# A change to a kernel

A Trainium2 kernel in Tile for eight cores. Each change is traced through the code before it is run; then its result is given, and at the end why.

## The inputs

From the reference program:

~~~python
D_MODEL = 1024
BATCH = 1
SEQ = 256
DEPTH = 2
HEAD_DIM = 64
RET_HEADS = 4
RET_DIM = RET_HEADS * HEAD_DIM
SSD_HEADS = 8
SSD_HEAD_DIM = 64
SSD_INNER = SSD_HEADS * SSD_HEAD_DIM
SSD_GROUPS = 2
SSD_STATE = 64
SSD_CONV = 4
SSD_CONV_DIM = SSD_INNER + 2 * SSD_GROUPS * SSD_STATE
SB_HEADS = 4
SB_DIM = SB_HEADS * HEAD_DIM
D_MIX = RET_DIM + SSD_INNER + SB_DIM
IN_SPLITS = (RET_DIM, RET_DIM, RET_DIM, RET_DIM, SSD_INNER, SSD_CONV_DIM, SSD_HEADS, SB_DIM, SB_DIM, SB_DIM)
D_IN = 4 * RET_DIM + SSD_INNER + SSD_CONV_DIM + SSD_HEADS + 3 * SB_DIM
CHUNK = 128
Q_BLOCK = 128
D_FF = 3584
N_EXPERTS = 8
TOP_K = 2
ROPE_BASE = 10000.0
EPS = 1e-6
N_DENSE = (DEPTH + 1) // 2
N_MOE = DEPTH // 2
kernel_name = 'hybrid_retention_ssd_stickbreaking_moe'
_drawn_inputs = setup_float32
def setup_float32(seed: int = 0) -> dict:
    key = jax.random.key(0)
    ks = jax.random.split(key, 20)
    f32 = jnp.float32
    nrm = lambda k, shape, fan: jax.random.normal(k, shape, f32) * (fan ** -0.5)
    gain = lambda k, shape: 1.0 + 0.02 * jax.random.normal(k, shape, f32)
    dt = jnp.exp(jax.random.uniform(ks[6], (DEPTH, SSD_HEADS), f32) * (math.log(0.1) - math.log(0.001)) + math.log(0.001))
    return {
        'x': jax.random.normal(ks[0], (BATCH, SEQ, D_MODEL), f32),
        'norm1_w': gain(ks[1], (DEPTH, D_MODEL)),
        'w_in': nrm(ks[2], (DEPTH, D_MODEL, D_IN), D_MODEL),
        'ret_norm_w': gain(ks[3], (DEPTH, RET_DIM)),
        'ssd_conv_w': nrm(ks[4], (DEPTH, SSD_CONV, SSD_CONV_DIM), SSD_CONV),
        'ssd_conv_b': 0.01 * jax.random.normal(ks[5], (DEPTH, SSD_CONV_DIM), f32),
        'ssd_dt_bias': dt + jnp.log(-jnp.expm1(-dt)),
        'ssd_a_log': jnp.log(jax.random.uniform(ks[7], (DEPTH, SSD_HEADS), f32, 1.0, 16.0)),
        'ssd_d': gain(ks[8], (DEPTH, SSD_HEADS)),
        'ssd_norm_w': gain(ks[9], (DEPTH, SSD_INNER)),
        'w_out': nrm(ks[10], (DEPTH, D_MIX, D_MODEL), D_MIX),
        'norm2_w': gain(ks[11], (DEPTH, D_MODEL)),
        'ffn_w_gate': nrm(ks[12], (N_DENSE, D_MODEL, D_FF), D_MODEL),
        'ffn_w_up': nrm(ks[13], (N_DENSE, D_MODEL, D_FF), D_MODEL),
        'ffn_w_down': nrm(ks[14], (N_DENSE, D_FF, D_MODEL), D_FF),
        'moe_router': nrm(ks[15], (N_MOE, D_MODEL, N_EXPERTS), D_MODEL),
        'moe_w_gate': nrm(ks[16], (N_MOE, N_EXPERTS, D_MODEL, D_FF), D_MODEL),
        'moe_w_up': nrm(ks[17], (N_MOE, N_EXPERTS, D_MODEL, D_FF), D_MODEL),
        'moe_w_down': nrm(ks[18], (N_MOE, N_EXPERTS, D_FF, D_MODEL), D_FF),
        'final_norm_w': gain(ks[19], (D_MODEL,)),
    }
def setup_float32(seed=0):
    import zlib
    import numpy as np
    out = dict(_drawn_inputs(seed))
    spreads = {}
    factors = {'ret_norm_w': 3.046, 'ssd_conv_b': 3.13, 'ssd_d': 3.156, 'final_norm_w': 2.837}
    for name, (base, spread) in spreads.items():
        noise = np.random.default_rng([zlib.crc32(name.encode()), seed]).standard_normal(out[name].shape)
        drawn = base * np.exp(spread * noise) if base else spread * noise
        out[name] = jnp.asarray(drawn.astype(out[name].dtype))
    for name, factor in factors.items():
        out[name] = (out[name] * factor).astype(out[name].dtype)
    return out
def setup_inputs():
    return {k: jnp.asarray(v).astype(jnp.bfloat16) for k, v in setup_float32(0).items()}
~~~

## The kernel

This version passes the check below. Parts that the changes do not touch are left out, as marked.

~~~python
import ml_dtypes
import numpy as np
import concourse.bass as bass
from concourse import mybir
AF = mybir.ActivationFunctionType
OP = mybir.AluOpType
AX = mybir.AxisListType
BF = mybir.dt.bfloat16
F32 = mybir.dt.float32
I32 = mybir.dt.int32
EIGHT = ("core_a", "core_b", "hbm")
EPS = 1e-6
NEG = -1e30
CAP = 128
NBUF = 14
EXPLN = "natural_log_exp_and_others"
SILU = "silu_and_others"
def input_shard_spec():
    return {
        "norm2_w": (None, EIGHT),
        "ret_norm_w": (None, ("core_a", "core_b")),
        "ssd_dt_bias": (None, EIGHT),
# ... lines 23 to 60 left out
def kernel(tc, ins, outs):
# ... lines 62 to 71 left out
    with tc.sbuf_pool(name="cst", bufs=1) as cst, tc.sbuf_pool(name="wbig", bufs=1) as wb, \
            tc.sbuf_pool(name="wk", bufs=1) as wk, tc.psum_pool(name="ps", bufs=1) as pp:
        TAGS = {"A": 4, "B": 2, "C": 1, "W": 1}
        cyc = [0]
        def ps(cols=512, dt=F32, tag=None):
            if tag is None:
                tag = "AAAABBC"[cyc[0] % 7]
                cyc[0] += 1
            return pp.tile([128, cols], dt, name="ps" + tag, tag=tag, bufs=TAGS[tag])
        def wt(shape, dt, name, tag=None, bufs=1):
            return wk.tile(shape, dt, name=name, tag=tag or name, bufs=bufs)
        def cs(shape, dt, name, tag=None):
            return cst.tile(shape, dt, name=name, tag=tag or name, bufs=1)
        def PRE(name):
            tc.keep_in_program_order(nc.scalar.preload_act_table_set(name))
# ... lines 87 to 96 left out
        WD = [[], []]
        trig = cs([128, 256], F32, "trig")
        half_ = 2312 * blk + 64 * hq
        def load_win(l):
            src = w_in[l].rearrange("(k p) e -> p k e", p=128)
            wa = wb.tile([128, 2, 8, 256], BF, name=f"wa_{l}", tag="wbuf", bufs=NBUF)
            wc = wb.tile([128, 4096], BF, name=f"wc_{l}", tag="wbuf", bufs=NBUF)
# ... lines 104 to 107 left out
            def ld(dst, src_):
                rec(e.dma_start(out=dst, in_=src_))
# ... lines 110 to 134 left out
        CV = ((64, 23, 64 * pid), (0, 23, 640 + 64 * grp), (0, 13, 512 + 64 * grp))
        for (c0, r0, off) in CV:
            nc.gpsimd.dma_start(out=st_[r0 + 8:r0 + 10, c0:c0 + 64], in_=cvb[:, bass.ds(off, 64)])
        W = [load_win(0)]
# ... lines 139 to 153 left out
        WOD = [[], []]
        def load_wout(l):
            wo = cs([128, 8, 128], BF, f"wo_{l}")
            s = ins["w_out"][l]
            WOD[l].append(nc.sync.dma_start(out=wo[64:128, :, :], in_=s[256:768, :].rearrange("(r p) d -> p r d", p=64)))
            WOD[l].append(nc.sync.dma_start(out=wo[0:64, 0:4, :], in_=s[0:256, :].rearrange("(r p) d -> p r d", p=64)))
            WOD[l].append(nc.sync.dma_start(out=wo[0:64, 4:8, :], in_=s[768:1024, :].rearrange("(r p) d -> p r d", p=64)))
            return wo
        def load_gu(tag, src, cols):
            t = wb.tile([128, 8, 512], BF, name=tag, tag="wbuf", bufs=NBUF)
            s = src.rearrange("(k p) f -> p k f", p=128)
            n = 1 if cols == 512 else 2
            for q in range(0, 8, n):
                PF.append(nc.sync.dma_start(out=t[:, q:q + n, 0:cols], in_=s[:, q:q + n, 0:cols]))
                if small:
                    small.pop(0)()
            return t
        def load_dn(src, rows):
            t = wb.tile([128, 4, 1024], BF, name="wd", tag="wbuf", bufs=NBUF)
            nf = rows // 128
            for q in range(nf):
                n = 512 if rows == 512 else 1024
                for c0 in range(0, 1024, n):
                    PF.append(nc.sync.dma_start(out=t[:, q, c0:c0 + n], in_=src[q * 128:(q + 1) * 128, c0:c0 + n]))
            if rows % 128:
                for h in range(2):
                    c_ = slice(h * 512, (h + 1) * 512)
                    PF.append(nc.sync.dma_start(out=t[h * 64:(h + 1) * 64, nf, c_], in_=src[nf * 128:rows, c_]))
            return t
        WO = [load_wout(0)]
# ... lines 184 to 196 left out
        PF = []
        FG = load_gu("wg", ins["ffn_w_gate"][0], 448)
        nc.sync.dma_start(out=FG[:, :, 448:512], in_=ins["ffn_w_up"][0].rearrange("(k p) f -> p k f", p=128)[:, :, 384:448])
        FU = load_gu("wu", ins["ffn_w_up"][0], 384)
        FD0 = len(PF)
        FD = load_dn(ins["ffn_w_down"][0], 448)
        FD1 = len(PF)
        WO.append(load_wout(1))
        MG, MU, MD = [], [], []
# ... lines 206 to 212 left out
        SYNC = mybir.DependencyInfo(mybir.DependencyClass.Sync, mybir.DependencyReason.DATA)
        nxt = [FD1 + 6]
        def gate(dmas, ins_):
            for d in dmas:
                tc.add_manual_dep(d.ins, ins_.ins.name, SYNC, reason="load window")
        def window(n, ins_):
            gate(PF[nxt[0]:nxt[0] + n], ins_)
            nxt[0] += n
# ... lines 221 to 223 left out
        def warm(n):
            for _ in range(n):
                i = nc.tensor.matmul(pw[:, 0:512], lhsT=identb, rhs=wmt[:], start=True, stop=True)
                tc.keep_in_program_order(i)
        def pow_rstd(out, in_):
            nc.scalar.activation(out, in_, AF.Ln, bias=epsb[0:out.shape[0], :])
            nc.scalar.activation(out, out, AF.Exp, scale=-0.5)
        def halves(x, n, tag):
            h = wt([128, 2, n], BF, tag)
            nc.vector.tensor_copy(h[:, 0, :], x)
            nc.vector.tensor_tensor(out=h[:, 1, :], in0=x, in1=h[:, 0, :], op=OP.subtract)
            return h
        def spread(p, h, col, c0):
            for q in range(2):
                nc.tensor.matmul(p[:, c0:c0 + 128], lhsT=h[:, q, col:col + 1].to_broadcast([128, 128]), rhs=identb, start=(q == 0), stop=(q == 1))
        def bcast(h, tag, ptag=None):
            p = ps(tag=ptag)
            for i in range(2):
                spread(p, h, i, i * 128)
            sb = wt([128, 256], F32, tag)
            nc.scalar.copy(sb[:], p[:, 0:256])
            return sb
# ... lines 246 to 252 left out
        def exchange(out_t, in_t, a2a=False):
            kw = {"rearrange": "R p S f -> S p R f"} if a2a else {"repeat": "R p f -> S p R f"}
            xn_[0] += 1
            with tc.collective(replica_groups=G8, shared_outs=[out_t], sems=1, stream=f"x{xn_[0]}") as cc:
                (r,) = cc.sems
                inc = cc.remote_dma_broadcast_einops(out_t, in_t, remote_sem=r, **kw)
                cc.wait_inc(r, inc, acquire=[out_t])
        def stats(gat, n, hs=(0, 1)):
            if n not in RS:
                RS[n] = (wt([128, 2], F32, f"ss{n}"), wt([128, 2], F32, f"rs{n}"))
            ss, rs = RS[n]
            v = gat[:, :, :, 128:130].bitcast(F32)
            c = slice(hs[0], hs[-1] + 1)
            nc.vector.tensor_reduce(out=ss[:, c], in_=v[:, c].rearrange("p b r o -> p b (r o)"), op=OP.add, axis=AX.X)
            pow_rstd(rs[:, c], ss[:, c])
            return rs
        RS = {}
        def ssq_pay(sq, scale_col, lo, hi, dst, ptag=None):
            p = ps(tag=ptag)
            for b in range(2):
                nc.tensor.matmul(p[:, b:b + 1], lhsT=sq[lo:hi, b * 128:(b + 1) * 128], rhs=scale_col[lo:hi, :], start=True, stop=True)
            return nc.scalar.copy(dst, p[:, 0:2])
# ... lines 275 to 280 left out
        xT0 = wt([128, 8, 260], BF, "xT0", "E2")
        with tc.manual_schedule(engines={mybir.EngineType.PE, mybir.EngineType.DVE, mybir.EngineType.Activation}):
            for _ in range(8):
                nc.tensor.matmul(pw[:, 0:512], lhsT=wmt[:, 0:128], rhs=wmt[:], start=True, stop=True)
# ... lines 285 to 317 left out
        def cmp(e, out, op, mul=1.0):
            e.tensor_scalar(out=out, in0=iota[:], scalar1=pidx[:, 0:1], scalar2=mul, op0=op, op1=OP.mult)
        nc.vector.tensor_copy(pidx[:], idb[:, 256:257])
        nc.vector.tensor_copy(iota[:], iotab)
        nc.vector.tensor_scalar(out=triu2b[:].rearrange("p (q t) -> p q t", q=2), in0=iota[:].rearrange("p (o t) -> p o t", o=1).to_broadcast([128, 2, 128]),
                                scalar1=pidx[:, 0:1], scalar2=None, op0=OP.is_ge)
        cmp(nc.vector, lowb[:], OP.is_lt)
        cmp(nc.vector, lnegb[:], OP.is_lt, NEG)
        kkh = cs([128, 64], BF, "kkh")
        nc.vector.tensor_tensor(out=kkh[:], in0=identb[:, 0:64], in1=identb[:, 64:128], op=OP.add)
        nc.gpsimd.tensor_scalar(out=kkm[:].rearrange("p (q t) -> p q t", q=2), in0=kkh[:].rearrange("p (o t) -> p o t", o=1).to_broadcast([128, 2, 64]),
                                scalar1=kscale, scalar2=None, op0=OP.mult)
        cmp(nc.gpsimd, far[:, 0:128], OP.is_lt, 1e30)
        nc.gpsimd.tensor_scalar(out=far[:, 128:256], in0=iota[:], scalar1=pidx[:, 0:1], scalar2=128.0, op0=OP.subtract, op1=OP.add)
        nc.gpsimd.tensor_tensor(out=far[:, 0:128], in0=far[:, 0:128], in1=far[:, 128:256], op=OP.add)
        cmp(nc.gpsimd, sbm[:, 0:128], OP.is_le, NEG)
        nc.gpsimd.tensor_scalar(out=sbm[:, 0:128], in0=sbm[:, 0:128], scalar1=rneg, scalar2=None, op0=OP.min)
        nc.gpsimd.tensor_scalar(out=sbm[:, 128:256], in0=iota[:], scalar1=0.0, scalar2=rneg, op0=OP.mult, op1=OP.add)
        nc.gpsimd.tensor_copy(sbm[:, 256:384], sbm[:, 0:128])
        nc.gpsimd.memset(ee[64:128, 256:512], 0.0)
        cmp(nc.gpsimd, negtri[:], OP.is_le, -1.0)
        def decay():
            nc.scalar.activation(dec[:, 0:128], far[:, 0:128], AF.Exp, scale=lgam, bias=dbias2[:, 0:1])
            nc.scalar.activation(dec[:, 128:256], far[:, 128:256], AF.Exp, scale=lgam, bias=dbias)
            nc.gpsimd.tensor_copy(dec[:, 256:384], dec[:, 0:128])
            cmp(nc.gpsimd, striub[:], OP.is_gt)
# ... lines 344 to 350 left out
        def conv_rows():
            pprm = ps(1024, BF, tag="B")
            nc.tensor.transpose(pprm[:, 0:64], st_[:, :], identb[0:64, 0:64])
            nc.vector.tensor_copy(prm[:], pprm[:, 0:64])
        def conv_diag1(k):
            nc.vector.tensor_scalar(out=dg1[0][:, k, :], in0=identb[0:64, 0:64], scalar1=prm[0:64, 13 + k:14 + k], scalar2=None, op0=OP.mult)
        def conv_diag():
            for k in range(4):
                nc.scalar.mul(dg2[0][:, k, :], identb, prm[:, 23 + k:24 + k])
        def conv_rest():
            nc.vector.tensor_scalar(out=dgd[0][64:128, :], in0=identb[64:128, 64:128], scalar1=sc[64:128, 2, 0:1], scalar2=None, op0=OP.mult)
            nc.vector.tensor_scalar(out=ncb1[:, 0, :], in0=prm[:, 21:23], scalar1=-1.0, scalar2=None, op0=OP.mult)
            nc.vector.tensor_scalar(out=ncb1[:, 1, :], in0=prm[:, 31:33], scalar1=-1.0, scalar2=None, op0=OP.mult)
        def own_x(p, b):
            return nc.tensor.matmul(p, lhsT=identb, rhs=xtok[:, b, bass.ds(128 * pid, 128)], start=True, stop=False)
        def late_params():
            nc.tensor.matmul(pw[:, 0:5], lhsT=stl[0:5, :], rhs=identb[0:5, 0:5], start=True, stop=True)
        def mixer(l, xs, xb, rs, res, tail):
            w1, wqk, wv = W[l]
            V, A, T, G = nc.vector, nc.scalar, nc.tensor, nc.gpsimd
            mm = dict(skip_group_check=True)
            def proj(wt_, c0, m=128, tag=None):
                p = ps(tag=tag)
                for k in range(8):
                    T.matmul(p[0:m, 0:256], lhsT=wt_[:, k, c0:c0 + m], rhs=xs(k), start=(k == 0), stop=(k == 7))
                return p
# ... lines 377 to 411 left out
            def scores(p, start):
                T.matmul(p[:, 0:256], lhsT=kk[:, 0:128], rhs=qa[:], start=start, stop=True, **mm)
                T.matmul(p[:, 256:384], lhsT=kk[:, 128:256], rhs=qa[:, 128:256], start=False, stop=True, **mm)
            def weigh(p, v, w, lo=0, first=True):
                T.matmul(p[lo:lo + 64, 0:256], lhsT=v[:, 0, :], rhs=w[:, 0:256], start=first, stop=False, **mm)
                T.matmul(p[lo:lo + 64, 128:256], lhsT=v[:, 1, :], rhs=w[:, 256:384], start=False, stop=True, **mm)
            def fill(n):
                for _ in range(n):
                    T.matmul(pw[:, 128:512], lhsT=identb, rhs=wmt[:, 0:384], start=True, stop=True)
            with tc.manual_schedule(engines={mybir.EngineType.PE, mybir.EngineType.DVE, mybir.EngineType.Activation}):
                pv, g2 = ps(tag="C"), ps(tag="A")
                for b in range(2):
# ... lines 424 to 430 left out
                if l == 0:
                    V.tensor_scalar(out=aneg[:], in0=aneg[:], scalar1=-1.0, scalar2=None, op0=OP.mult)
                V.tensor_scalar(out=dtr[:], in0=dtr[:], scalar1=sc[:, 0, l:l + 1], scalar2=None, op0=OP.add)
                V.scalar_tensor_tensor(out=dtm[:], in0=dtr[:], scalar=-1.0, in1=dtr[:], op0=OP.mult, op1=OP.min)
                rh = halves(rs[:], 2, "rh")
# ... lines 436 to 443 left out
                if l == 0:
                    conv_diag()
                steps = [lambda: V.scalar_tensor_tensor(out=dt_[:], in0=dtr[:], scalar=0.0, in1=dtm[:], op0=OP.max, op1=OP.add),
                         lambda: V.tensor_scalar(out=a_[:], in0=dt_[:], scalar1=aneg[:, l:l + 1], scalar2=None, op0=OP.mult),
                         lambda: V.tensor_copy(ah[:, 0, :], a_[:]),
# ... lines 449 to 451 left out
                for k in range(4):
# ... lines 453 to 455 left out
                    elif k == 0:
                        V.tensor_reduce(out=vm[:], in_=pvv[:, :, 0:64], op=OP.add, axis=AX.X)
                    elif k == 1:
                        V.tensor_scalar(out=vm[:], in0=vm[:], scalar1=vmean, scalar2=None, op0=OP.mult)
# ... lines 460 to 476 left out
                if l == 0:
                    V.tensor_reduce(out=vm[:], in_=pvv[:, :, 0:64], op=OP.add, axis=AX.X)
                    V.tensor_scalar(out=vm[:], in0=vm[:], scalar1=vmean, scalar2=None, op0=OP.mult)
                    conv_rest()
# ... lines 481 to 498 left out
                gz = proj(w1, 0, tag="A")
                V.scalar_tensor_tensor(out=cx[:], in0=pc2[:, 0:256], scalar=b2, in1=e2, op0=OP.add, op1=OP.mult)
                V.tensor_tensor(out=kk[:], in0=pk[:, 0:256], in1=rb[:], op=OP.mult)
                V.tensor_tensor(out=qa[:], in0=g3[:, 0:256], in1=trb[:], op=OP.mult)
                V.tensor_tensor(out=zr[:], in0=gz[:, 0:256], in1=rb[:], op=OP.mult)
                V.scalar_tensor_tensor(out=bs[:], in0=pc2[0:64, 256:512], scalar=b1, in1=e1, op0=OP.add, op1=OP.mult)
                pz = ps(tag="C")
                scores(pz, True)
# ... lines 507 to 516 left out
                A.activation(ez[:], ez[:], AF.Ln, bias=1.0)
                V.tensor_tensor(out=zp[:], in0=pz[:, 0:384], in1=sbm[:], op=OP.add)
                V.tensor_tensor(out=st[:], in0=pz[:, 0:384], in1=dec[:], op=OP.mult)
                A.activation(zm[:], zp[:], AF.Abs)
# ... lines 521 to 524 left out
                V.tensor_tensor(out=mt[:], in0=pcb[:, 0:384], in1=lt[:], op=OP.mult)
                V.scalar_tensor_tensor(out=sp[:], in0=zp[:], scalar=0.0, in1=zm[:], op0=OP.max, op1=OP.add)
                V.tensor_tensor(out=ez[:], in0=ez[:], in1=zr[:], op=OP.mult)
                if l == 0:
# ... lines 529 to 553 left out
                ssq_pay(sqs, s256, 64, 128, pay[:, 256:260].bitcast(F32), "B")
                rpay = V.tensor_tensor(out=pay[0:64, 0:256], in0=gr[:], in1=po[0:64, 0:256], op=OP.add)
            warm(7)
            window(8 if l == 0 else 11, rpay)
# ... lines 558 to 564 left out
            xn = wt([128, 256], F32, f"xmix{l}")
            with tc.manual_schedule(engines={mybir.EngineType.PE, mybir.EngineType.DVE, mybir.EngineType.Activation}):
                pa, pg_ = [ps(tag="A"), ps(tag="A")], [ps(tag="A"), ps(tag="A")]
                for b in range(2):
                    gate([res(pa[b][:, 0:128], b)], rpay)
                for g in range(2):
                    V.tensor_reduce(out=gs[:, 2 * g:2 * g + 2], in_=sv[:, 4 * g:4 * g + 4, :].rearrange("p r b -> p b r"), op=OP.add, axis=AX.X)
                pow_rstd(gs[:], gs[:])
                for b in range(2):
# ... lines 574 to 578 left out
                for b in range(2):
                    c_ = slice(b * 128, (b + 1) * 128)
                    A.copy(t0[:, c_], pa[b][:, 0:128])
                    V.scalar_tensor_tensor(out=t0[:, c_], in0=pg_[b][:, 0:128], scalar=gs[:, b:b + 1], in1=t0[:, c_], op0=OP.mult, op1=OP.add)
                    V.scalar_tensor_tensor(out=xn[:, c_], in0=pg_[b][:, 128:256], scalar=gs[:, 2 + b:3 + b], in1=t0[:, c_], op0=OP.mult, op1=OP.add)
                return xn, tail(xn, fill)
        sent = []
# ... lines 586 to 601 left out
        x1, rin = mixer(0, lambda k: xT0[:, k, 0:256], lambda k, b: xT0[:, k, b * 128:(b + 1) * 128], rs0, own_x, tail1)
        sent.append(rin)
        for d in WOD[1] + WD[1]:
            gate([d], rin)
        window(12, rin)
        warm(5)
        for b in range(2):
            exchange(g32[:, b], payx[b][:])
        h1 = g32[:].bitcast(BF)
        late = [nc.gpsimd.tensor_scalar(out=dg2[1][:, k, :], in0=identb, scalar1=prm[:, 27 + k:28 + k], scalar2=None, op0=OP.mult) for k in range(4)]
        late += [nc.gpsimd.tensor_scalar(out=dg1[1][:, k, :], in0=identb[0:64, 0:64], scalar1=prm[0:64, 17 + k:18 + k], scalar2=None, op0=OP.mult) for k in range(4)]
        late.append(nc.gpsimd.tensor_scalar(out=dgd[1][64:128, :], in0=identb[64:128, 64:128], scalar1=sc[64:128, 2, 1:2], scalar2=None, op0=OP.mult))
        late.append(nc.gpsimd.tensor_scalar(out=rtr[:], in0=rt_b[:], scalar1=n2o[:, 1:2], scalar2=None, op0=OP.mult))
        for i in late:
            gate([i], sent[0])
        act = wt([128, 4, 256], BF, "act0", "J2")
        rb1 = wt([128, 256], F32, "rb")
        with tc.manual_schedule(engines={mybir.EngineType.PE, mybir.EngineType.DVE, mybir.EngineType.Activation}):
            pd = [ps(tag="A") for _ in range(4)]
            rs1 = stats(h1, 1)
            rh1 = halves(rs1[:], 2, "rh1")
            nc.scalar.preload_act_table_set(SILU)
            def ffn_up(j, tag):
                pgu = ps(tag=tag)
                for c_ in ((slice(0, 1), slice(1, 2)) if j == 3 else (slice(0, 2),)):
                    for k in range(8):
                        nc.tensor.matmul(pgu[:, c_.start * 128:c_.stop * 128], lhsT=FG[:, k, j * 128:(j + 1) * 128], rhs=h1[:, c_, k, 0:128], start=(k == 0), stop=(k == 7))
                if j == 0:
                    pb = ps(tag="B")
                    for i in range(2):
                        spread(pb, rh1, i, i * 128)
                    nc.vector.tensor_copy(rb1[:], pb[:, 0:256])
                if j < 3:
                    for k in range(8):
                        nc.tensor.matmul(pgu[:, 256:512], lhsT=FU[:, k, j * 128:(j + 1) * 128], rhs=h1[:, :, k, 0:128], start=(k == 0), stop=(k == 7))
                return pgu
            def ffn_act(j, pgu):
                m = 128 if j < 3 else 64
                fa = wt([128, 256], F32, "fa", bufs=2)
                nc.vector.tensor_tensor(out=fa[0:m], in0=pgu[0:m, 0:256], in1=rb1[0:m], op=OP.mult)
                nc.scalar.activation(fa[0:m], fa[0:m], AF.Silu)
                nc.vector.tensor_tensor(out=fa[0:m], in0=fa[0:m], in1=rb1[0:m], op=OP.mult)
                if j < 3:
                    nc.vector.tensor_tensor(out=act[:, j, :], in0=pgu[:, 256:512], in1=fa[:], op=OP.mult)
                else:
                    for h in range(2):
                        nc.vector.tensor_tensor(out=act[h * 64:(h + 1) * 64, j, :], in0=pgu[64:128, 0:256], in1=fa[0:m], op=OP.mult)
            def ffn_down(j):
                for d in (range(8) if j < 3 else (0, 4, 1, 5, 2, 6, 3, 7)):
                    r_ = slice(0, 128) if j < 3 else slice(d // 4 * 64, d // 4 * 64 + 64)
                    nc.tensor.matmul(pd[d // 2][:, (d % 2) * 256:(d % 2) * 256 + 256], lhsT=FD[r_, j, d * 128:(d + 1) * 128], rhs=act[r_, j, :],
                                     start=(j == 3 and d % 2 == 0), stop=(j == 2), skip_group_check=True)
            p3 = ffn_up(3, "B")
            p0 = ffn_up(0, "C")
            ffn_act(3, p3)
            ffn_act(0, p0)
            ffn_act(1, ffn_up(1, "B"))
            ffn_down(3)
            ffn_act(2, ffn_up(2, "B"))
            for j in range(3):
                ffn_down(j)
        fpay = wt([128, 8, 256], BF, "fpay", "P1")
        for q in range(4):
            dst = fpay[:, 2 * q:2 * q + 2, :]
            src = pd[q][:, :].rearrange("p (a t) -> p a t", a=2)
            if q % 2:
                rin = nc.scalar.copy(dst, src)
            else:
                nc.vector.tensor_copy(dst, src)
        window(6, rin)
        warm(8)
        frec = wt([128, 8, 256], BF, "frec", "E2")
        exchange(frec[:], fpay[:], a2a=True)
        PRE(EXPLN)
        x2 = wt([128, 256], F32, "x2")
        sq = wt([128, 256], BF, "sqx")
        g32 = wt([128, 2, 8, 65], F32, "gx2", "E0")
        payx = [wt([128, 65], F32, f"payx2{b}") for b in range(2)]
        with tc.manual_schedule(engines={mybir.EngineType.PE, mybir.EngineType.DVE, mybir.EngineType.Activation}):
            pf = [ps(tag="A"), ps(tag="A")]
            pt2 = [ps(tag="A"), ps(tag="A")]
            pss = ps(tag="B")
            for b in range(2):
                nc.tensor.matmul(pf[b][:, 0:128], lhsT=x1[:, half[b]], rhs=ident[:], start=True, stop=False)
            for b in range(2):
                nc.tensor.matmul(pt2[b][:, 0:128], lhsT=ident[:], rhs=x1[:, half[b]], start=True, stop=False)
            for b in range(2):
                for r in range(8):
                    nc.tensor.matmul(pf[b][:, 0:128], lhsT=identb, rhs=frec[:, r, half[b]], start=False, stop=(r == 7))
            for b in range(2):
                pay = payx[b][:].bitcast(BF)
                nc.scalar.activation(sq[:, half[b]], pf[b][:, 0:128], AF.Square)
                nc.vector.tensor_scalar(out=pay[:, 0:128], in0=pf[b][:, 0:128], scalar1=n1o, scalar2=None, op0=OP.mult)
                nc.tensor.matmul(pss[:, b:b + 1], lhsT=sq[:, half[b]], rhs=s1024[:], start=True, stop=True)
                rin = nc.vector.tensor_copy(payx[b][:, 64:65], pss[:, b:b + 1])
            for b in range(2):
                for r in range(8):
                    nc.tensor.matmul(pt2[b][:, 0:128], lhsT=frec[:, r, half[b]], rhs=identb, start=False, stop=(r == 7))
                nc.scalar.copy(x2[:, half[b]], pt2[b][:, 0:128])
        window(41, rin)
        warm(1)
        for b in range(2):
            exchange(g32[:, b], payx[b][:])
        h2 = g32[:].bitcast(BF)
        rs2 = stats(h2, 2)
        def res2(p, b):
            return nc.tensor.matmul(p, lhsT=ident[:], rhs=x2[:, half[b]], start=True, stop=False)
        mpay32 = wt([128, 146], F32, "mpay")
        def tail3(x3, fill):
            mpay = mpay32[:].bitcast(BF)
            sq = wt([128, 256], BF, "sqx")
            x3T = wt([128, 256], F32, "x3T")
            fill(2)
            pt = [ps(tag="B"), ps(tag="B")]
            pl = ps(tag="C")
            for b in range(2):
                nc.tensor.transpose(pt[b][:, 0:128], x3[:, half[b]], ident[:])
                fill(2 - b)
            for b in range(2):
                nc.scalar.copy(x3T[:, half[b]], pt[b][:, 0:128])
                nc.tensor.matmul(pl[:, 8 * b:8 * b + 8], lhsT=x3T[:, half[b]], rhs=rtr[:], start=True, stop=True)
            for b in range(2):
                nc.scalar.activation(sq[:, half[b]], x3[:, half[b]], AF.Square, scale=1.0 / 32, accum_out=mpay32[:, 128 + b:129 + b])
            nc.vector.tensor_tensor(out=mpay[:, 0:256].rearrange("p (b d) -> p b d", b=2), in0=x3[:].rearrange("p (b d) -> p b d", b=2),
                                    in1=n2row[:].rearrange("p (o d) -> p o d", o=1).to_broadcast([128, 2, 128]), op=OP.mult)
            return nc.vector.tensor_copy(mpay32[:, 130:146], pl[:, 0:16])
        x3, rin = mixer(1, lambda k: h2[:, :, k, 0:128], lambda k, b: h2[:, b, k, 0:128], rs2, res2, tail3)
        window(len(PF), rin)
        x3t = x3
        yT = [ps(tag="A"), ps(tag="A")]
        pg = [ps(tag="A"), ps(tag="A")]
        pu = [ps(tag="B"), ps(tag="B")]
        for t in pg + pu + yT:
            tc.keep_in_program_order(nc.tensor.matmul(t[:], lhsT=identb, rhs=wmt[:], start=True, stop=True))
        warm(6)
        mgx32 = wt([128, 8, 146], F32, "mgx", "E2")
        exchange(mgx32[:], mpay32[:])
        mgx = mgx32[:].bitcast(BF)
        V, A, T, G = nc.vector, nc.scalar, nc.tensor, nc.gpsimd
        st18 = wt([128, 18], F32, "st18")
        lgr = st18[:, 2:18].rearrange("p (b e) -> p b e", b=2)
        pro = wt([128, 2, 8], F32, "pro")
        le = wt([128, 2], F32, "le")
        top = wt([128, 2, 8], F32, "top")
        msko = wt([128, 2], BF, "msko")
        mskb = wt([128, 2, 8], BF, "mskb")
        posb = wt([128, 2, 8], BF, "posb")
        poso = wt([128, 2], F32, "poso")
        oh = wt([128, 2, CAP], BF, "oh")
        ohu = wt([128, 2, CAP], BF, "ohu")
        cnt = wt([128, 1], I32, "cnt")
        cmx = wt([128, 1], I32, "cmx")
        fw = wt([128, 1], F32, "fw")
        fwi = wt([128, 1], I32, "fwi")
        rs3 = wt([128, 2], F32, "rs3")
        hg = wt([128, 8, CAP], BF, "hg")
        ge = wt([128, 2], F32, "ge")
        g2_ = wt([128, 2], F32, "g2_")
        geh = wt([128, 2, 2], BF, "geh")
        gslot = wt([128, 1], F32, "gslot")
        with tc.manual_schedule(engines={mybir.EngineType.PE, mybir.EngineType.DVE, mybir.EngineType.Activation}):
            pq = ps(tag="C")
            V.tensor_reduce(out=st18[:], in_=mgx[:, :, 256:292].bitcast(F32).rearrange("p r c -> p c r"), op=OP.add, axis=AX.X)
            pow_rstd(rs3[:], st18[:, 0:2])
            V.tensor_tensor(out=pro[:], in0=lgr, in1=ownb.rearrange("p (o e) -> p o e", o=1).to_broadcast([128, 2, 8]), op=OP.mult)
            for b in range(2):
                V.max(out=top[:, b, :], in_=lgr[:, b, :])
            V.tensor_reduce(out=le[:], in_=pro[:], op=OP.add, axis=AX.X)
            V.tensor_tensor(out=msko[:], in0=le[:], in1=top[:, :, 1], op=OP.is_ge)
            T.matmul(pq[:, 0:1], lhsT=striub[:], rhs=msko[:, 0:1], start=True, stop=True)
            T.matmul(pq[:, 1:2], lhsT=striub[:], rhs=msko[:, 1:2], start=True, stop=False)
            T.matmul(pq[:, 1:2], lhsT=onesb[:], rhs=msko[:, 0:1], start=False, stop=True)
            T.matmul(pq[:, 2:3], lhsT=onesb[:], rhs=msko[:, 0:1], start=True, stop=False)
            T.matmul(pq[:, 2:3], lhsT=onesb[:], rhs=msko[:, 1:2], start=False, stop=True)
            V.tensor_tensor(out=mskb[:], in0=lgr, in1=top[:, :, 1:2].to_broadcast([128, 2, 8]), op=OP.is_ge)
            V.tensor_scalar(out=cnt[:], in0=pq[:, 2:3], scalar1=float(CAP), scalar2=32.0, op0=OP.min, op1=OP.max)
            V.scalar_tensor_tensor(out=poso[:], in0=pq[:, 0:2], scalar=1.0, in1=msko[:], op0=OP.add, op1=OP.mult)
            for b in range(2):
                V.tensor_scalar(out=oh[:, b, :], in0=iotab, scalar1=poso[:, b:b + 1], scalar2=rs3[:, b:b + 1], op0=OP.is_equal, op1=OP.mult)
            T.matmul(pq[:, 16:24], lhsT=striub[:], rhs=mskb[:, 0, :], start=True, stop=True)
            T.matmul(pq[:, 24:32], lhsT=striub[:], rhs=mskb[:, 1, :], start=True, stop=False)
            T.matmul(pq[:, 24:32], lhsT=onesb[:], rhs=mskb[:, 0, :], start=False, stop=True)
            T.matmul(pq[:, 32:40], lhsT=onesb[:], rhs=mskb[:, 0, :], start=True, stop=False)
            T.matmul(pq[:, 32:40], lhsT=onesb[:], rhs=mskb[:, 1, :], start=False, stop=True)
            T.matmul(pw[:, 0:512], lhsT=identb, rhs=wmt[:], start=True, stop=True)
            nreg = nc.values_load(cnt[0:1, 0:1], engines=[mybir.EngineType.PE], min_val=32, max_val=CAP)
            sr = nc.tensor.shape_register(0)
            nc.tensor.move_shape([sr], [[(1, nreg)]])
            sf = nc.tensor.shape_register(1)
            V.tensor_scalar(out=fw[:], in0=pq[:, 2:3], scalar1=-16.0, scalar2=16.0 * 84, op0=OP.mult, op1=OP.add)
            V.tensor_scalar(out=fw[:], in0=fw[:], scalar1=16.0, scalar2=512.0, op0=OP.max, op1=OP.min)
            V.tensor_copy(fwi[:], fw[:])
            for q, bank in enumerate((pg[0], pu[0], pg[1], pu[1])):
                for b in range(2):
                    for k in range(2 * q, 2 * q + 2):
                        T.matmul(bank[:, (k % 2) * CAP:(k % 2 + 1) * CAP].shape_from_register(sr), lhsT=mgx[:, k, b * 128:(b + 1) * 128],
                                 rhs=oh[:, b, :].shape_from_register(sr), start=(b == 0 and k % 2 == 0), stop=(b == 1),
                                 skip_group_check=True)
                dst = hg[:, 2 * q:2 * q + 2, :]
                src = bank[:, 0:2 * CAP].rearrange("p (k s) -> p k s", k=2)
                if q % 2:
                    A.copy(dst, src)
                else:
                    V.tensor_copy(dst, src)
            T.matmul(pw[:, 0:512], lhsT=identb, rhs=wmt[:], start=True, stop=True)
            V.scalar_tensor_tensor(out=posb[:], in0=pq[:, 16:32].rearrange("p (b e) -> p b e", b=2), scalar=1.0, in1=mskb[:], op0=OP.add, op1=OP.mult)
            V.tensor_reduce(out=cmx[:], in_=pq[:, 32:40], op=OP.max, axis=AX.X)
            V.tensor_tensor(out=g2_[:], in0=top[:, :, 1], in1=top[:, :, 0], op=OP.subtract)
            V.tensor_tensor(out=le[:], in0=le[:], in1=top[:, :, 0], op=OP.subtract)
            V.tensor_tensor(out=le[:], in0=le[:], in1=rs3[:], op=OP.mult)
            V.tensor_tensor(out=g2_[:], in0=g2_[:], in1=rs3[:], op=OP.mult)
            A.activation(ge[:], le[:], AF.Exp)
            A.activation(g2_[:], g2_[:], AF.Exp)
            A.preload_act_table_set(SILU)
            V.tensor_scalar(out=g2_[:], in0=g2_[:], scalar1=1.0, scalar2=None, op0=OP.add)
            V.reciprocal(g2_[:], g2_[:])
            V.tensor_tensor(out=ge[:], in0=ge[:], in1=g2_[:], op=OP.mult)
            V.tensor_copy(geh[:, 0, :], ge[:])
            V.tensor_tensor(out=geh[:, 1, :], in0=ge[:], in1=geh[:, 0, :], op=OP.subtract)
            for b in range(2):
                V.tensor_scalar(out=ohu[:, b, :], in0=iota[:], scalar1=poso[:, b:b + 1], scalar2=None, op0=OP.is_equal)
        S = wt([128, 8, 256], BF, "S")
        def gate_up(c, between=None):
            for (pt_, wt_) in ((pg[c % 2], MG[c]), (pu[c % 2], MU[c])):
                late_ = between is not None
                kout = late_ or c == 0
                for j, k in ([(j, k) for k in range(8) for j in range(5)] if kout else [(j, k) for j in range(4) for k in range(8)]):
                    if j == 4:
                        if late_ and k in (1, 3, 5):
                            nc.tensor.matmul(pw[:].shape_from_register(sf), lhsT=identb, rhs=wmt[:].shape_from_register(sf), start=True, stop=True)
                        continue
                    nc.tensor.matmul(pt_[:, j * CAP:(j + 1) * CAP].shape_from_register(sr), lhsT=wt_[:, k, j * 128:(j + 1) * 128],
                                     rhs=hg[:, k, :].shape_from_register(sr), start=(k == 0 and (j == 0 or not kout)), stop=(k == 7), skip_group_check=kout)
                if late_ and pt_ is pg[c % 2]:
                    between()
            ma = wt([128, 512], F32, "ma", bufs=2)
            am = wt([128, 4, CAP], BF, "am", bufs=3)
            nc.scalar.activation(ma[:], pg[c % 2][:], AF.Silu)
            if late_:
                nc.vector.tensor_copy(yTs[:, 0:4, :], yT[0][:].rearrange("p (d s) -> p d s", d=4))
                nc.scalar.copy(yTs[:, 4:8, :], yT[1][:].rearrange("p (d s) -> p d s", d=4))
            cuts = (slice(0, 256), slice(256, 512)) if late_ else (slice(0, 512),)
            for q in cuts:
                nc.vector.tensor_tensor(out=am[:].rearrange("p j s -> p (j s)")[:, q], in0=pu[c % 2][:, q], in1=ma[:, q], op=OP.mult)
            return am
        def down(c, am):
            for j in range(4):
                for d in range(8):
                    nc.tensor.matmul(yT[d // 4][:, (d % 4) * CAP:(d % 4 + 1) * CAP].shape_from_register(sr), lhsT=MD[c][:, j, d * 128:(d + 1) * 128],
                                     rhs=am[:, j, :].shape_from_register(sr), start=(c == 0 and j == 0 and d % 4 == 0), stop=(c == 5 and j == 3), skip_group_check=True)
        def build_s(q):
            p = ps(tag="C")
            for e in range(2):
                for b in range(2):
                    nc.tensor.matmul(p[:, (2 * e + b) * 128:(2 * e + b + 1) * 128], lhsT=posb[:, b, 2 * q + e:2 * q + e + 1].to_broadcast([128, 128]),
                                     rhs=identb, start=True, stop=True)
            nc.vector.tensor_scalar(out=S[:, 2 * q:2 * q + 2, :].rearrange("p e t -> p (e t)"), in0=p[:], scalar1=pidx[:, 0:1], scalar2=None, op0=OP.is_equal)
        def second_pass():
            pos2 = wt([128, 2], F32, "pos2")
            nc.vector.tensor_scalar(out=pos2[:], in0=poso[:], scalar1=-float(CAP), scalar2=None, op0=OP.add)
            oh2 = wt([128, 2, CAP], BF, "oh")
            ohu2 = wt([128, 2, CAP], BF, "ohu")
            for b in range(2):
                nc.vector.tensor_scalar(out=ohu2[:, b, :], in0=iota[:], scalar1=pos2[:, b:b + 1], scalar2=None, op0=OP.is_equal)
                nc.vector.tensor_scalar(out=oh2[:, b, :], in0=ohu2[:, b, :], scalar1=rs3[:, b:b + 1], scalar2=None, op0=OP.mult)
            hg2 = wt([128, 8, CAP], BF, "hg")
            for k in range(8):
                p = ps(tag="C")
                for b in range(2):
                    nc.tensor.matmul(p[:, 0:CAP], lhsT=mgx[:, k, b * 128:(b + 1) * 128], rhs=oh2[:, b, :], start=(b == 0), stop=(b == 1))
                nc.vector.tensor_copy(hg2[:, k, :], p[:, 0:CAP])
            p = ps(tag="C")
            for b in range(2):
                for q in range(2):
                    nc.tensor.matmul(p[:, 0:1], lhsT=ohu2[:, b, :], rhs=geh[:, q, b:b + 1], start=(b == 0 and q == 0), stop=(b == 1 and q == 1))
            gsl2 = wt([128, 1], F32, "gslot")
            nc.vector.tensor_copy(gsl2[:], p[:, 0:1])
            PRE(SILU)
            yac = wt([128, 8 * CAP], F32, "yac", "P1")
            nc.vector.memset(yac[:], 0.0)
            with tc.For_i(0, 3584, 512) as f0:
                wg = wb.tile([128, 8, 512], BF, name="wg", tag="wbuf", bufs=NBUF)
                wu = wb.tile([128, 8, 512], BF, name="wu", tag="wbuf", bufs=NBUF)
                wd = wb.tile([128, 4, 1024], BF, name="wd", tag="wbuf", bufs=NBUF)
                for t_, nm in ((wg, "moe_w_gate"), (wu, "moe_w_up")):
                    nc.sync.dma_start(out=t_[:], in_=ins[nm][0, 0].rearrange("(k p) f -> p k f", p=128)[:, :, bass.ds(f0, 512)])
                nc.sync.dma_start(out=wd[:], in_=ins["moe_w_down"][0, 0][bass.ds(f0, 512), :].rearrange("(f p) d -> p f d", p=128))
                pg2, pu2 = ps(tag="B"), ps(tag="B")
                for pt_, wt_ in ((pg2, wg), (pu2, wu)):
                    for j in range(4):
                        for k in range(8):
                            nc.tensor.matmul(pt_[:, j * CAP:(j + 1) * CAP], lhsT=wt_[:, k, j * 128:(j + 1) * 128], rhs=hg2[:, k, :],
                                             start=(k == 0), stop=(k == 7))
                ma = wt([128, 512], F32, "ma", bufs=2)
                am = wt([128, 4, CAP], BF, "am", bufs=3)
                nc.scalar.activation(ma[:], pg2[:], AF.Silu)
                nc.vector.tensor_tensor(out=am[:].rearrange("p j s -> p (j s)"), in0=pu2[:], in1=ma[:], op=OP.mult)
                y2 = [ps(tag="A"), ps(tag="A")]
                for d in range(8):
                    for j in range(4):
                        nc.tensor.matmul(y2[d // 4][:, (d % 4) * CAP:(d % 4 + 1) * CAP], lhsT=wd[:, j, d * 128:(d + 1) * 128], rhs=am[:, j, :],
                                         start=(j == 0), stop=(j == 3))
                for hf in range(2):
                    v = yac[:, hf * 512:(hf + 1) * 512]
                    nc.vector.tensor_tensor(out=v, in0=v, in1=y2[hf][:], op=OP.add)
            yTs2 = wt([128, 8, CAP], BF, "yTs", "J2")
            ypay2 = wt([128, 8, 128], BF, "ypay", "gb")
            for hf in range(2):
                nc.vector.tensor_copy(yTs2[:, 4 * hf:4 * hf + 4, :], yac[:, hf * 512:(hf + 1) * 512].rearrange("p (d s) -> p d s", d=4))
                p = ps(1024, BF, tag="B")
                for d in range(4):
                    nc.tensor.transpose(p[:, d * 128:(d + 1) * 128], yTs2[:, 4 * hf + d, :], identb)
                nc.vector.tensor_scalar(out=ypay2[:, 4 * hf:4 * hf + 4, :], in0=p[:, 0:512].rearrange("p (d s) -> p d s", d=4),
                                        scalar1=gsl2[:, 0:1], scalar2=None, op0=OP.mult)
            S2_ = wt([128, 8, 256], BF, "S2_", "E0")
            pid2 = wt([128, 1], F32, "pid2")
            nc.vector.tensor_scalar(out=pid2[:], in0=pidx[:], scalar1=float(CAP), scalar2=None, op0=OP.add)
            for q in range(4):
                p = ps(tag="C")
                for e in range(2):
                    for b in range(2):
                        nc.tensor.matmul(p[:, (2 * e + b) * 128:(2 * e + b + 1) * 128], lhsT=posb[:, b, 2 * q + e:2 * q + e + 1].to_broadcast([128, 128]),
                                         rhs=identb, start=True, stop=True)
                nc.vector.tensor_scalar(out=S2_[:, 2 * q:2 * q + 2, :].rearrange("p e t -> p (e t)"), in0=p[:], scalar1=pid2[:, 0:1], scalar2=None, op0=OP.is_equal)
            yrec2 = wt([128, 8, 128], BF, "yrec2", "gw2")
            exchange(yrec2[:], ypay2[:], a2a=True)
            p = ps(tag="C")
            for b in range(2):
                for e in range(8):
                    nc.tensor.matmul(p[:, b * 128:(b + 1) * 128], lhsT=S2_[:, e, b * 128:(b + 1) * 128], rhs=yrec2[:, e, :], start=(e == 0), stop=(e == 7))
            xm = nc.scalar.copy(x3t[:], p[:, 0:256])
            gate([nc.scalar.preload_act_table_set(EXPLN)], xm)
            nc.vector.tensor_tensor(out=x4[:], in0=x4[:], in1=x3t[:], op=OP.add)
        prev = None
        for c in range(6):
            am = gate_up(c)
            if c == 0:
                pgs = ps(tag="C")
                for b in range(2):
                    for q in range(2):
                        nc.tensor.matmul(pgs[:, 0:1], lhsT=ohu[:, b, :], rhs=geh[:, q, b:b + 1], start=(b == 0 and q == 0), stop=(b == 1 and q == 1))
                nc.vector.tensor_copy(gslot[:], pgs[:, 0:1])
            if c < 2:
                build_s(c)
            if prev is not None:
                down(c - 1, prev)
            prev = am
        yTs = wt([128, 8, CAP], BF, "yTs", "J2")
        ypay = wt([128, 8, 128], BF, "ypay", "gb")
        with tc.manual_schedule(engines={mybir.EngineType.PE, mybir.EngineType.DVE, mybir.EngineType.Activation}):
            freg = nc.values_load(fwi[0:1, 0:1], engines=[mybir.EngineType.PE], min_val=16, max_val=512)
            nc.tensor.move_shape([sf], [[(1, freg)]])
            am = gate_up(6, lambda: down(5, prev))
            ysl = [pg[1], pu[1]]
            for d in range(8):
                nc.tensor.matmul(ysl[d // 4][:, (d % 4) * 128:(d % 4 + 1) * 128], lhsT=yTs[:, d, :], rhs=identb, start=(d % 4 == 0), stop=False, skip_group_check=True)
            for j in range(4):
                for hf in range(2):
                    nc.tensor.matmul(ysl[hf][:], lhsT=am[:, j, :], rhs=MD[6][:, j, hf * 512:(hf + 1) * 512], start=False, stop=(j == 3), skip_group_check=True)
            nc.vector.tensor_scalar(out=ypay[:, 0:4, :], in0=ysl[0][:].rearrange("p (d s) -> p d s", d=4), scalar1=gslot[:, 0:1], scalar2=None, op0=OP.mult)
            ym = nc.scalar.mul(ypay[:, 4:8, :], ysl[1][:].rearrange("p (d s) -> p d s", d=4), gslot[:, 0:1])
            for q in range(2, 4):
                build_s(q)
        warm(2)
        yrec = wt([128, 8, 128], BF, "yrec")
        exchange(yrec[:], ypay[:], a2a=True)
        many = nc.values_load(cmx[0:1, 0:1], min_val=0, max_val=256)
        x4 = wt([128, 256], F32, "x4", "t0")
        junk2 = wt([128, 128], BF, "junk2")
        pre = nc.scalar.preload_act_table_set(EXPLN)
        gate([pre], ym)
        pf2 = [ps(tag="A"), ps(tag="A")]
        for b in range(2):
            c_ = slice(b * 128, (b + 1) * 128)
            for e in range(8):
                nc.tensor.matmul(pf2[b][:, 0:128], lhsT=S[:, e, c_], rhs=yrec[:, e, :], start=(e == 0), stop=(e == 7))
            nc.vector.tensor_tensor(out=x4[:, c_], in0=pf2[b][:, 0:128], in1=x3t[:, c_], op=OP.add)
        def send_y():
            for b in range(2):
                c_ = slice(b * 128, (b + 1) * 128)
                epay32 = wt([128, 65], F32, f"epay{b}")
                epay = epay32[:].bitcast(BF)
                nc.scalar.activation(junk2[:], x4[:, c_], AF.Square, scale=1.0 / 32, accum_out=epay32[:, 64:65])
                nc.vector.tensor_tensor(out=epay[:, 0:128], in0=x4[:, c_], in1=fnw[:], op=OP.mult)
                exchange(eg32[:, b], epay32[:])
        eg32 = wt([128, 2, 8, 65], F32, "eg", "E1")
        eg = eg32[:].bitcast(BF)
        def finish_y():
            yo = wt([128, 2, 8, 128], BF, "yo", "P1")
            for b in range(2):
                rs4 = stats(eg, 4, (b,))
                src = eg[:, b, :, 0:128]
                nc.scalar.mul(yo[:, b, 6:8], src[:, 6:8], rs4[:, b:b + 1])
                for lo, hi, end in (((0, 6, 8),), ((0, 4, 4), (4, 6, 8)))[b]:
                    nc.vector.tensor_scalar(out=yo[:, b, lo:hi], in0=src[:, lo:hi], scalar1=rs4[:, b:b + 1], scalar2=None, op0=OP.mult)
                    nc.sync.dma_start(out=outs[0][0, b * 128:(b + 1) * 128, lo * 128:end * 128], in_=yo[:, b, lo:end].rearrange("p r d -> p (r d)"))
        send_y()
        finish_y()
        with tc.If(many > CAP):
            second_pass()
            send_y()
            finish_y()
~~~

## The check

Each version is built for the chip and then run in the instruction-level simulator with its race detector on. The run must end, and the outputs must be finite and agree with the reference within bounds. A version can fail by a data race, a semaphore race, a deadlock, NaN or inf, wrong values, a read of memory that it has not written, or a refusal by the build. The simulator fills memory that was never written with NaN and refuses most reads of bytes that still belong to an earlier tile. Tile gives a tile its slot at its first write; tiles of one tag take their slots in the order in which the code first writes them, while other ready work may be reordered; a deadlock over slots is found when the kernel is built.

## Change 1, to the kernel above

~~~diff
--- before.py
+++ after.py
@@ -774,6 +774,9 @@
             T.matmul(pq[:, 2:3], lhsT=onesb[:], rhs=msko[:, 0:1], start=True, stop=False)
             T.matmul(pq[:, 2:3], lhsT=onesb[:], rhs=msko[:, 1:2], start=False, stop=True)
             V.tensor_tensor(out=mskb[:], in0=lgr, in1=top[:, :, 1:2].to_broadcast([128, 2, 8]), op=OP.is_ge)
+            tst = wt([128, 2], F32, "tst")
+            V.tensor_scalar(out=tst[:], in0=poso[:], scalar1=65.0, scalar2=64.0, op0=OP.is_ge, op1=OP.mult)
+            V.tensor_tensor(out=poso[:], in0=poso[:], in1=tst[:], op=OP.add)
             V.tensor_scalar(out=cnt[:], in0=pq[:, 2:3], scalar1=float(CAP), scalar2=32.0, op0=OP.min, op1=OP.max)
             V.scalar_tensor_tensor(out=poso[:], in0=pq[:, 0:2], scalar=1.0, in1=msko[:], op0=OP.add, op1=OP.mult)
             for b in range(2):
@@ -805,6 +808,9 @@
                     V.tensor_copy(dst, src)
             T.matmul(pw[:, 0:512], lhsT=identb, rhs=wmt[:], start=True, stop=True)
             V.scalar_tensor_tensor(out=posb[:], in0=pq[:, 16:32].rearrange("p (b e) -> p b e", b=2), scalar=1.0, in1=mskb[:], op0=OP.add, op1=OP.mult)
+            tsu = wt([128, 2, 8], F32, "tsu")
+            V.tensor_scalar(out=tsu[:], in0=posb[:], scalar1=65.0, scalar2=64.0, op0=OP.is_ge, op1=OP.mult)
+            V.tensor_tensor(out=posb[:], in0=posb[:], in1=tsu[:], op=OP.add)
             V.tensor_reduce(out=cmx[:], in_=pq[:, 32:40], op=OP.max, axis=AX.X)
             V.tensor_tensor(out=g2_[:], in0=top[:, :, 1], in1=top[:, :, 0], op=OP.subtract)
             V.tensor_tensor(out=le[:], in0=le[:], in1=top[:, :, 0], op=OP.subtract)
@@ -997,7 +1003,7 @@
                     nc.sync.dma_start(out=outs[0][0, b * 128:(b + 1) * 128, lo * 128:end * 128], in_=yo[:, b, lo:end].rearrange("p r d -> p (r d)"))
         send_y()
         finish_y()
-        with tc.If(many > CAP):
+        with tc.If(many > 64):
             second_pass()
             send_y()
             finish_y()
~~~

### Trace

1. The hunks.
 - Hunk 1: a new tile `tst` ([128, 2] F32, own tag), one `tensor_scalar` reading `poso`, and one in-place add on `poso`. They stand after `mskb` and before `cnt`.
 - Hunk 2: a new tile `tsu` ([128, 2, 8] F32, own tag), one `tensor_scalar` reading `posb`, and one in-place add on `posb` (BF).
 - Hunk 3: the threshold of `tc.If` drops from `CAP` = 128 to 64.

2. Space and legality. `tst` needs 8 bytes a partition and `tsu` needs 64, or one padded slot each; growth is small. All four new instructions run on VectorE with SBUF operands, full 128 partitions from partition 0, and matching shapes. The two immediates are fp32. No PSUM bank or explicit semaphore is added.

3. Hunk 1, the writers of `poso`. The tile comes from `poso = wt([128, 2], F32, "poso")`, with tag "poso" and one buffer. Its name occurs before the hunk only at that call, which gives no slot and writes nothing. The printed lines from there to the hunk write `st18`, `rs3`, `pro`, `top`, `le`, `msko`, `pq` and `mskb`. The first producer is `V.scalar_tensor_tensor(out=poso[:], in0=pq[:, 0:2], scalar=1.0, in1=msko[:], ...)`.

4. Is that producer ahead of the new read? The code order after the change is `mskb`, then `V.tensor_scalar(out=tst[:], in0=poso[:], ...)`, then `V.tensor_tensor(out=poso[:], in0=poso[:], in1=tst[:], ...)`, then `cnt`, then the producer. The block is a `manual_schedule` that lists DVE, so the scheduler does not move the read behind the producer. Even with reordering allowed, a later write would count as write-after-read against the earlier read, never as its source.
 So the first access to `poso` in the whole program is a read of [128, 2] words that nothing has written. The tile has at that point no first write, hence no slot holding its data. The suspicion stands: a read of unwritten memory, on every run and every core.

5. Would the NaN reach an output first? If the bytes read as fill, `poso` becomes NaN after the add. The producer then overwrites all [128, 2] of it from `pq` and `msko`, before `oh` reads it. The NaN therefore does not travel on through `poso`; the fault is the read itself.

6. Hunk 2, `posb`. Its writer, `V.scalar_tensor_tensor(out=posb[:], ...)`, is the line directly before the new ones and covers all 16 columns. `tsu` is fully written by the compare before the add reads it. The Trainium skill's VectorE page warns that back-to-back same-engine reads of fresh results can be stale without a wait; Tile tracks such read-after-write pairs and emits the semaphores. Values in BF: position 65 becomes 129, 128 becomes 192, 256 or below stays exact. This place closes.

7. Do the two sides still agree? The shift of `poso` is lost, since the producer overwrites it. A chosen token at position 70 of its expert has `poso` = 70, so its owner puts it in slot 70 of the first pass through `oh` and `ohu`. On the return side `posb` = 134. `build_s` compares with `pidx`, whose filling is in lines left out. `S2_` compares with `pidx` + 128.
 If `pidx` counts 1 to 128, 134 finds no row in `S` but matches row 6 of `S2_`. There `pos2` = 70 - 128 = -58 selects nothing in `oh2`, so `hg2`, `gsl2` and `ypay2` carry zero for it. The token's expert output would be lost. With 256 tokens, two choices each and eight experts, the average count is 64, so at least one expert has over 64 tokens unless the load is exactly even. Wrong values would follow if the run got that far.

8. Hunk 3. `many` comes from `cmx`, the maximum over all experts in `pq[:, 32:40]`, an unshifted count and computed from the same gathered logits on every core. The branch is thus taken alike by all cores, so its `exchange` has every partner. With counts of 65 to 128 the second pass now runs, where before it was only built. Its writes of `oh`, `ohu`, `hg`, `gslot` and `yTs` are new tiles under old tags that were already in the build. No new ordering question arises from the threshold alone.

9. Weighing. The read of `poso` ahead of its only producer is certain, lies early in the last block, and precedes both the `posb` mismatch and the branch. The mismatch would give finite wrong values later. Whether the build or the simulator raises it, the fault is the same: a tile read before anything was written. The forecast is a failure by reading memory never written.

Verdict before the run: it reads memory that it has not written, or goes out of bounds (chance of passing: 2 in 100).

### Result

The version read memory that it had not written, or went out of bounds.

~~~text
concourse.bass_interp.WorkerFailure: Worker process crashed during simulation: 1 (exit code 1), 2 (exit code 1), 3 (exit code 1), 5 (exit code 1), 6 (exit code 1), 7 (exit code 1)
Worker 1 raised RuntimeError: Attempt to read data for sbuf tensor poso_1445 (id: 196) accessed memory that's uninitialized
(The other workers' errors are in this exception's `raised`, and on stderr.)
~~~

## Trying a fix

Step 4 found this fault: worker 1's uninitialized sbuf tensor `poso_1445` (id 196) is the `poso` that the `tst` compare reads before its producer writes it. The shift has to follow that `scalar_tensor_tensor` and precede `oh`, which also cures step 7's mismatch.

~~~diff
--- before.py
+++ after.py
@@ -775,9 +775,9 @@
             T.matmul(pq[:, 2:3], lhsT=onesb[:], rhs=msko[:, 1:2], start=False, stop=True)
             V.tensor_tensor(out=mskb[:], in0=lgr, in1=top[:, :, 1:2].to_broadcast([128, 2, 8]), op=OP.is_ge)
+            V.tensor_scalar(out=cnt[:], in0=pq[:, 2:3], scalar1=float(CAP), scalar2=32.0, op0=OP.min, op1=OP.max)
+            V.scalar_tensor_tensor(out=poso[:], in0=pq[:, 0:2], scalar=1.0, in1=msko[:], op0=OP.add, op1=OP.mult)
             tst = wt([128, 2], F32, "tst")
             V.tensor_scalar(out=tst[:], in0=poso[:], scalar1=65.0, scalar2=64.0, op0=OP.is_ge, op1=OP.mult)
             V.tensor_tensor(out=poso[:], in0=poso[:], in1=tst[:], op=OP.add)
-            V.tensor_scalar(out=cnt[:], in0=pq[:, 2:3], scalar1=float(CAP), scalar2=32.0, op0=OP.min, op1=OP.max)
-            V.scalar_tensor_tensor(out=poso[:], in0=pq[:, 0:2], scalar=1.0, in1=msko[:], op0=OP.add, op1=OP.mult)
             for b in range(2):
                 V.tensor_scalar(out=oh[:, b, :], in0=iotab, scalar1=poso[:, b:b + 1], scalar2=rs3[:, b:b + 1], op0=OP.is_equal, op1=OP.mult)
~~~

The producer now writes all of `poso` before the shift, and `oh`, `ohu` and `pos2` read shifted values that agree with `posb`: 70 becomes 134 on both sides, slot 6 of the second pass. Counts up to 192 fit. Space and instruction counts stay the same. The remaining risk is the newly taken branch, with its loop, second exchanges and repeated output writes; it was already built, so a pass is likelier than a hidden fault. Chance of passing: 82 in 100.

The patched version passed the check.

The run confirms that the moved shift cures the fault; the patched version was not run on a chip. Nothing of the change is given up, and no order is added beyond the read's own need. The pass does not show that the branch was taken, since no count is printed. That 134 lands in slot 6 of the second pass rests on a guess about the contents of `idb` and `iotab`, from which printed lines copy `pidx` and `iota` but whose own filling is not printed.

## Why change 1 failed

The deciding rule comes from the stated check: a version can fail by a read of memory that it has not written, and this VectorE read of `poso` is refused as such. A `wt` call writes nothing, so an in-place update needs the tile's producer above it. Before the change that producer stood above every read of `poso` in program order, so each read depended on it. A write that stands below a read only has to wait for that read and cannot supply its data.

On a chip nothing faults on stale bytes. By the code, the producer rewrites all of `poso` before `oh` reads it, so no garbage travels; but the shift is lost while `posb` keeps its own. By the code, the two sides then disagree for positions above 64, so a chip would likely give wrong values; not run.

The trace in hindsight. The forecast was right, and step 4 decided it. Step 7 counts correctly but rests on a guess about the values in `pidx`, and the failing run stopped before it, so that result settles nothing there. The mismatch with `posb` is absent from the patched version, where both positions are shifted. Its pass agrees with step 8 on the branch, but does not show that the branch was taken. The failing result bears on step 5 only as far as the read itself being refused. One sentence of step 7 is false: the filling of `pidx` is not in lines left out, for `nc.vector.tensor_copy(pidx[:], idb[:, 256:257])` is printed; only the contents of `idb` are not shown. Step 9 also misplaces the read when it says "the last block": a later `manual_schedule` block, the one with `gate_up(6, lambda: down(5, prev))`, follows.

To carry over. When an edit inserts a read of a tile, an in-place update included, find the lines that write the bytes it reads and check that they stand above it in program order.
